# A change to a kernel

A Trainium2 kernel in raw Bass. Each change is traced through the code before it is run; then its result is given, and at the end why.

## The inputs

From the reference program:

~~~python
D_MODEL = 1024
BATCH = 1
SEQ = 256
DEPTH = 2
N_MIXERS = 2
CONV_WIDTH = 3
ATTN_GROUPS = ((128, 1), (512, 4), (2048, 16))
N_GROUPS = len(ATTN_GROUPS)
HEADS_PER_GROUP = 5
HEAD_DIM = 64
ATTN_WIDTH = N_GROUPS * HEADS_PER_GROUP * HEAD_DIM
ROPE_THETA = 10000.0
D_FF = 2816
N_EXPERTS = 8
TOP_K = 2
D_FF_EXPERT = 2816
RMS_EPS = 1e-6
N_EVEN = (DEPTH + 1) // 2
N_ODD = DEPTH // 2
GRID_W = 64
NA_HEADS = 4
SW_HEADS = 6
SW_KV_HEADS = 2
AX_HEADS = 6
AX_KV_HEADS = 2
MIX_WIDTH = (NA_HEADS + SW_HEADS + AX_HEADS) * HEAD_DIM
NA_WIN_ROWS = 8
NA_WIN_COLS = 16
SW_RADIUS = 128
BLOCK = 128
T5_BUCKETS = 32
T5_MAX_DIST = 128
FFN_HIDDEN = ((8 * D_MODEL + 3 * 256 - 1) // (3 * 256)) * 256
IN_SPLITS = (NA_HEADS * HEAD_DIM, NA_HEADS * HEAD_DIM, NA_HEADS * HEAD_DIM,
             SW_HEADS * HEAD_DIM, SW_KV_HEADS * HEAD_DIM, SW_KV_HEADS * HEAD_DIM,
             AX_HEADS * HEAD_DIM, AX_KV_HEADS * HEAD_DIM, AX_KV_HEADS * HEAD_DIM)
IN_WIDTH = sum(IN_SPLITS)
def setup_inputs(seed=0):
    out = dict(first_inputs(seed))
    for name, value in second_inputs(seed + 1).items():
        if name != "x":
            out[name + "_2"] = value
    return out
def setup_inputs(seed=0):
    import zlib
    import numpy as np
    out = dict(_drawn_inputs(seed))
    spreads = {}
    factors = {'g_attn_2': 8.0,
     'rpb_na_2': 5.952,
     'sink_sw_2': 8.0,
     't5_table_2': 7.857,
     'gq_ax_2': 8.0,
     'gk_ax_2': 8.0,
     'g_group_2': 8.0,
     'g_ffn_2': 8.0,
     'g_final_2': 5.45}
    for name, (base, spread) in spreads.items():
        noise = np.random.default_rng([zlib.crc32(name.encode()), seed]).standard_normal(out[name].shape)
        drawn = base * np.exp(spread * noise) if base else spread * noise
        out[name] = __import__('jax').numpy.asarray(drawn.astype(out[name].dtype))
    for name, factor in factors.items():
        out[name] = (out[name] * factor).astype(out[name].dtype)
    return out
~~~

## The kernel

This version passes the check below. Parts that the changes do not touch are left out, as marked.

~~~python
import math
from contextlib import ExitStack
import concourse.bass as bass
import numpy as np
from concourse import mybir
F32 = mybir.dt.float32
F32R = mybir.dt.float32r
I32 = mybir.dt.int32
U32 = mybir.dt.uint32
ALU = mybir.AluOpType
ACT = mybir.ActivationFunctionType
AXX = mybir.AxisListType.X
P = 128
S = 256
T = S // P
D = 1024
DC = D // P
# ... lines 18 to 22 left out
HD = 64
EPS = 1e-6
# ... lines 25 to 27 left out
W1 = H1 * HD
# ... lines 29 to 35 left out
UNIT = 1024
R = 11
H = 6
AHEAD = 5
LEAD = 4
KR = 96
# ... lines 42 to 52 left out
N_IN2, N_WO2, N_FFN2 = 0, 16, 24
LAYER_UNITS = N_FFN2 + FFN_UNITS
V_NORM, V_C, V_CONV, V_GA, V_GF, V_GG, V_ROWS = 0, 32, 48, 72, 88, 104, 120
# ... lines 56 to 85 left out
HEAD_ORDER = (10, 1, 0, 11, 12, 3, 2, 13, 14, 5, 4, 15, 6, 7, 8, 9)
BIASED = [h for h in HEAD_ORDER if h < 10]
# ... lines 88 to 103 left out
    for at, f in ((C_COS, np.cos), (C_SIN, np.sin)):
# ... lines 105 to 125 left out
def build(nc, g, out, ctx):
# ... lines 127 to 131 left out
    xn = sb("x_normed", [P, T, D])
# ... lines 133 to 153 left out
    ale = sb("head_weights", [P, T, H2])
    ssx = sb("sum_squares", [P, 4, 16])
# ... lines 156 to 165 left out
    qkT = mx("qkT", [P, 16, S])
# ... lines 167 to 196 left out
    ps = ctx.enter_context(nc.psum_tensor("ps", [P, 8, 512], F32))
# ... lines 198 to 212 left out
    fa, fb = Flow("A"), Flow("B")
# ... lines 214 to 239 left out
    s_ptp, s_pte, s_pv = sem("probT_in_psum"), sem("probT_out"), sem("pv_in_psum")
    s_y, s_yTp, s_yTh, s_yTl = sem("y_ready"), sem("yT_in_psum"), sem("yT_high"), sem("yT_split")
    s_mask = sem("masks_in")
    s_bin = [sem(f"bias_in{i}") for i in range(BIAS_SLOTS)]
    s_al, s_ale = sem("lse_ready"), sem("lse_exp_done")
    s_ho, s_gsq = sem("heads_scaled"), sem("group_squares_summed")
# ... lines 246 to 263 left out
    def rows_source(w, rows=P):
        v = w.rearrange("(k p) n -> p k n", p=rows)
        return lambda n: (v[:, n, :], 1, D)
    def issue_unit(eng, f, n0, k, it, src, rows=P, moe_end=0):
# ... lines 268 to 303 left out
    def split_high(eng, f, n, it=0, rows=P, width=UNIT):
# ... lines 305 to 308 left out
        eng.activation(whi[:rows, n % H, 0:width], raw[:rows, n % R, 0:width], ACT.Copy).then_inc(f.hi, 1)
    def split_low(eng, f, n, it=0, rows=P, width=UNIT):
        eng.wait_ge(f.hi, n + 1 + FFN_UNITS * it)
        eng.tensor_tensor(low[:rows, n % R, 0:width], raw[:rows, n % R, 0:width],
                          whi[:rows, n % H, 0:width].bitcast(F32), ALU.subtract).then_inc(f.lo, 1)
# ... lines 314 to 339 left out
            b = g["b_mod_2"][l:l + 1, s * 3 * D:(s + 1) * 3 * D]
        return w, b
    def norm_gain(m):
# ... lines 343 to 348 stand in the diff
            return min(at + LEAD, FFN_UNITS)
        return FFN_UNITS
    HEADS_BEFORE = [0, H1, H1 + H2]
# ... lines 352 to 362 left out
    def bias_slot(nth):
        i = nth % BIAS_SLOTS
# ... lines 365 to 367 left out
    def _(sp):
# ... lines 369 to 380 left out
        def phase(f, n0, count, src, it=0, rows=P, between=0, moe_end=0, later=0, first=0):
            for k in range(first, count):
                issue_unit(sp, f, n0, k, it, src(k), rows, moe_end)
                mods(spread(between, MOD_FFN_OVER if count == FFN_UNITS else count, k - later))
# ... lines 385 to 387 left out
        def rows_of(w, rows=P):
            v = w.rearrange("(k p) n -> p k n", p=rows)
            return lambda k: (lambda slot: [(slot[:, :], v[:, k, :])])
        sp.dma_start(x[:, :, :], g["x"].rearrange("b (t p) d -> p (b t) d", p=P)).then_inc(s_x, 16)
        mods(MOD_COLS)
        def bias_load(a, nth):
# ... lines 394 to 402 left out
            else:
                for t in range(T):
                    src = bass.AP(tensor=scratch.tensor, offset=(i - 4) * REL + P * t, ap=[[1, P], [1, S]])
                    sp.dma_start(bias_slot(nth)[:, t, :], src).then_inc(s_bin[slot], 16)
# ... lines 407 to 416 left out
        sp.wait_ge(s_pv, H1)
# ... lines 418 to 421 left out
        def experts_pass(it, e):
            phase(fa, N_MOE, FFN_UNITS,
# ... lines 424 to 433 left out
        for l in range(2):
            n0 = l * LAYER_UNITS
            phase(fb, n0 + N_IN2, 16, lambda k: blocks(g["w_in_2"][l], 512)(4 * ORDER_IN2[k // 4] + k % 4),
                  between=MOD_GATE, moe_end=N_MOE + E * FFN_UNITS + E * FFN_UNITS * more)
            ffn2 = ffn_source(g["w_gu_2"][l][:, 0:F], g["w_gu_2"][l][:, F:2 * F], g["w_down_2"][l])
            sp.wait_ge(s_rstd, 5)
# ... lines 440 to 446 stand in the diff
                for i in (2 * p, 2 * p + 1):
                    h = HEAD_ORDER[i]
                    if h < 10 and BIASED.index(h) + BIAS_SLOTS < 10:
                        sp.wait_ge(s_max, HEADS_BEFORE[1 + l] + i + 1)
                        bias_load(1 + l, BIASED.index(h) + BIAS_SLOTS)
# ... lines 452 to 454 left out
            phase(fb, n0 + N_FFN2, FFN_UNITS, ffn2, first=3,
# ... lines 456 to 463 left out
    def _(pool):
        pool.memset(vecs, 0.0).then_inc(s_vz, 1)
        pool.wait_ge(s_vz, 1)
        rows = [(V_NORM, 32, g["norm_g"].rearrange("a b (k p) -> (a b k) p", p=P)),
# ... lines 468 to 473 left out
        for i, (at, n, src) in enumerate(rows):
            pool.dma_start(vecs[at:at + n, :], src).then_inc(s_vec[i], 16)
# ... lines 476 to 519 left out
        for grp, (c0, v0) in enumerate(((4, 1280), (8, 1920))):
# ... lines 521 to 529 left out
    YT0 = [0, 5, 9]
# ... lines 531 to 534 left out
    PAIRS = [tuple(range(8)), (0, 1, 3, 4, 5, 6, 2), (0, 1, 3, 4, 5, 6, 2)]
    @block.tensor
    def _(pe):
# ... lines 538 to 545 left out
        pe.matmul(ps[0:6, 6, 0:REL], qkT[0:33, 0, 0:6], qkv[0:33, 0:REL], start=True, stop=True).then_inc(s_bz, 1)
        def sum_cols(m):
# ... lines 548 to 550 left out
            at = 2 * DC if m == 3 else 0
# ... lines 552 to 562 left out
        def normed_T(s):
# ... lines 564 to 568 left out
            for t, banks in ((0, (0, 1)), (1, (0, 1)), (0, (2,)), (1, (2,)), (0, (3,)), (1, (3,))):
                for b in banks:
# ... lines 571 to 576 left out
                    for c in (b, b + 4):
                        at = (c // 4) * S + t * P
# ... lines 579 to 581 left out
        def conv_in():
            for n in range(24):
# ... lines 584 to 591 left out
                for ci in range(4):
                    bank = 2 * (nb % 2) + ci // 2
                    dst = ps[:, bank, (ci % 2) * S:(ci % 2 + 1) * S]
                    for kk in range(2):
                        col = kk * 512 + ci * P
                        k = 2 * kpair + kk
                        wh, wl = whi[:, n % H, col:col + P], low[:, n % R, col:col + P]
# ... lines 599 to 605 stand in the diff
                high, rest = (yTh, yTl) if conv and k < 4 else (hTh, hTl)
                return product(pe, ps[:, 2 * t + half, :],
                               high[0:rows, k, t * P:(t + 1) * P], rest[0:rows, k, t * P:(t + 1) * P],
# ... lines 609 to 614 stand in the diff
                if k < chunks - 2:
                    for t in range(T):
                        if conv and k == 0 and t == 1:
                            pe.wait_ge(s_cve, 2)
                        for half in range(2):
                            last = unit(k, t, half)
# ... lines 621 to 626 stand in the diff
                        unit(chunks - 2, t, half)
                        unit(chunks - 1, t, half).then_inc(s_part, 1)
                    else:
                        unit(chunks - 2, t, half).then_inc(f.used, 1)
                        unit(chunks - 1, t, half).then_inc(f.used, 1)
        def project_in(f, n0, nblocks, width, s, q0, d0, beside):
# ... lines 633 to 652 left out
        def qk_transposes(a, first, end):
            second = a > 0
            for nth in range(first, end):
                pair = PAIRS[a][nth]
# ... lines 657 to 659 left out
                for i in range(2):
                    c = 2 * pair + i
                    for t in range(T):
                        at = i * S + t * P
# ... lines 664 to 683 left out
        def attention(a):
            second = a > 0
            heads, order = head_list(second), head_order(second)
            n, i0 = len(heads), HEADS_BEFORE[a]
            pe.wait_ge(s_qte, TRANS_BEFORE[a] + TRANS[a] // 2)
            width = QKV2 if second else QKV1
            pairs = (n + 1) // 2
            pair = lambda p: range(2 * p, min(2 * p + 2, n)) if 0 <= p < pairs else ()
            for p in range(pairs + 2):
                if p and p < pairs:
                    pe.wait_ge(s_max, i0 + 2 * p)
                for qt in range(T):
                    for i in pair(p):
                        qc, qh, kc, kh, _ = heads[order[i]]
                        nk = key_tiles(second, qt) * P
                        last = pe.matmul(ps[:, 4 + i % 2, qt * S:qt * S + nk],
                                         qkT[qh * HD:(qh + 1) * HD, qc, qt * P:(qt + 1) * P],
                                         qkT[kh * HD:(kh + 1) * HD, kc, 0:nk], start=True, stop=True)
                        if qt == T - 1:
                            last.then_inc(s_sc_ps, 1)
                for j in pair(p - 1):
                    pe.wait_ge(s_exp, i0 + j + 1)
                    if j >= 2:
                        pe.wait_ge(s_pte, i0 + j - 1)
                    for qt in range(T):
                        for kt in range(key_tiles(second, qt)):
                            at = (qt * key_tiles(second, 0) + kt) * P
                            last = pe.transpose(ps[:, 6 + j % 2, at:at + P],
                                                prob[:, j % 2, qt, kt * P:(kt + 1) * P], ident)
                    last.then_inc(s_ptp, 1)
                for j in pair(p - 2):
                    pe.wait_ge(s_pte, i0 + j + 1)
                    h = order[j]
                    v = heads[h][4]
                    left, right = beside_later(order, j)
                    for qt in range(T):
                        dst = ps[:, 2 * qt + h // 8, (h % 8 - left) * HD:(h % 8 + 1 + right) * HD]
                        nk = key_tiles(second, qt)
                        for kt in range(nk):
                            at = kt * width + v
                            last = pe.matmul(dst, probT[:, j % 2, qt * key_tiles(second, 0) + kt, :],
# ... lines 725 to 739 stand in the diff
                last.then_inc(s_yTp, 1)
        def swiglu(f, n0, step0, tiles, it=0, first=(), hooks=None, gate=None):
            units, steps = FFN_UNITS * it, STEPS * it
            for j in range(STEPS + 2):
                if j < STEPS:
                    if j == 0:
                        for sm, v in first:
# ... lines 747 to 749 left out
                    for u in range(4):
                        n = n0 + POS["gu", j, u]
                        pe.wait_ge(f.lo, n + 1 + units)
                        for t in range(tiles):
                            for kk in range(2):
                                if j == 0 and t == 0 and hooks is None:
# ... lines 756 to 765 left out
                if 1 <= j <= STEPS:
# ... lines 767 to 770 left out
                    for t in range(tiles):
                        for kk in range(FK):
                            at = kk * S + t * P
# ... lines 774 to 814 left out
        project_out(fa, N_CONV_OUT, DC, P, lambda k: (s_cyT, 1 if k < 4 else k // 2), conv=True)
# ... lines 816 to 818 left out
        swiglu(fa, N_FFN0, 0, T, gate=1)
# ... lines 820 to 828 left out
            pe.wait_ge(s_htl, HT(3))
            sum_gate(2)
        project_in(fa, N_QKV1, 6, 480, 2, 0, 0, {(1, 3): gate2, (4, 0): queries, (5, 1): keys})
# ... lines 832 to 838 stand in the diff
        pe.wait_ge(s_rws, 1)
        for c in range(DC):
            pe.wait_ge(s_htl, HT(3) + c + 1)
            pe.matmul(ps[0:2 * E, 0, 0:S], rw[:, c, :], hTh[:, c, :], start=c == 0, stop=False)
            last = pe.matmul(ps[0:2 * E, 0, 0:S], rw[:, c, :], hTl[:, c, :], start=False, stop=c == DC - 1)
        last.then_inc(s_lg, 1)
        def back(t, c0, c1):
            for c in range(c0, c1):
# ... lines 847 to 921 left out
        for l in range(2):
# ... lines 923 to 933 left out
            project_in(fb, n0 + N_IN2, 4, 512, s, q0, d0, {(3, 2): first_pairs})
            sum_gate(s)
            pe.wait_ge(s_q, 3 + l)
            qk_transposes(1 + l, 3, 6)
            pe.wait_ge(s_qa, q0 + 4)
            pe.wait_ge(s_qd, d0 + 3)
# ... lines 940 to 947 stand in the diff
            swiglu(fb, n0 + N_FFN2, l * STEPS, T, gate=s + 1)
    @block.scalar
    def _(ac):
        chain = [0]
        def link(ins):
            chain[0] += 1
            ins.then_inc(ach, 1)
            ac.wait_ge(ach, chain[0])
# ... lines 956 to 958 left out
        ac.dma_start(qkT[0:32, 0, 0:6], g["t5_table_2"]).then_inc(s_t5, 16)
# ... lines 960 to 963 left out
        ac.activation(qkT[0:6, 1:3, :].rearrange("p a b -> p (a b)")[:, 0:REL], ps[0:6, 6, 0:REL], ACT.Copy)\
            .then_inc(s_bs, 1)
        ac.wait_ge(s_bs, 1)
        ac.dma_start(scratch, qkT[0:6, 1:3, :].rearrange("p a b -> p (a b)")[:, 0:REL]).then_inc(s_bw, 16)
# ... lines 968 to 976 left out
        def hT_high(s):
            ac.wait_ge(s_mcol, s + 1)
            for c in range(DC):
# ... lines 980 to 982 left out
                if s == 3 and c >= 4:
                    ac.activation(hf[:, c, :], ps[:, 4 + c % 4, (c // 4) * S:(c // 4 + 1) * S], ACT.Identity,
                                  scale=mod_ab[:, s % 2, 0, c:c + 1], bias=mod_ab[:, s % 2, 1, c:c + 1])\
                        .then_inc(s_haw, 1)
                ac.activation(hTh[:, c, :], ps[:, 4 + c % 4, (c // 4) * S:(c // 4 + 1) * S], ACT.Identity,
                              scale=mod_ab[:, s % 2, 0, c:c + 1], bias=mod_ab[:, s % 2, 1, c:c + 1])\
                    .then_inc(s_hth, 1)
        def squares(before):
            for part in range(PARTS):
                t, half = part // 2, part % 2
                ac.wait_ge(s_res, before + part + 1)
                ac.activation(xn[:, t, half * 512:(half + 1) * 512], x[:, t, half * 512:(half + 1) * 512], ACT.Square,
                              scale=1.0 / 32, accum_out=small[:, 100 + 2 * half + t:101 + 2 * half + t])\
                    .then_inc(s_sq, 1)
        def xn_half(s):
            ac.wait_ge(s_rstd, s + 1)
            ac.activation(xn[:, 1, 0:512], x[:, 1, 0:512], ACT.Copy, scale=small[:, 3:4]).then_inc(s_xna, 1)
        def highs(f, n0, a, b, rows=P, width=UNIT):
            for k in range(a, b):
                split_high(ac, f, n0 + k, 0, rows, width)
        def swiglu(f, n0, step0, tiles, it=0, skip=0, hooks=None, opening=None):
            k = skip
            for j in range(STEPS + 2):
                while k < split_ahead(j):
                    if k == H and opening is not None:
# ... lines 1008 to 1016 left out
                if 1 <= j <= STEPS:
                    i = j - 1
                    ac.wait_ge(f.tr, step0 + i + 1 + STEPS * it)
                    ac.activation(aTh[:, i % 2, :, 0:tiles * P],
                                  ps[:, 6, :].rearrange("p (k s) -> p k s", k=FK)[:, :, 0:tiles * P], ACT.Copy)\
# ... lines 1022 to 1028 stand in the diff
            for p in range((n + 1) // 2):
                pair = range(2 * p, min(2 * p + 2, n))
                for i in pair:
                    h = order[i]
                    ac.wait_ge(s_max, i0 + i + 1)
                    for qt in range(T):
                        nk = key_tiles(second, qt) * P
                        last = ac.activation(prob[:, i % 2, qt, 0:nk], prob[:, i % 2, qt, 0:nk], ACT.Exp,
                                             bias=negm(qt, h), scale=-1.0, accum_out=sums(qt, h))
# ... lines 1038 to 1043 stand in the diff
                        ac.wait_ge(s_pv, i0 + j - 1)
                    w = (key_tiles(second, 0) + key_tiles(second, 1)) * P
                    ac.activation(probT[:, j % 2, :, :].rearrange("p a b -> p (a b)")[:, 0:w],
                                  ps[:, 6 + j % 2, 0:w], ACT.Copy).then_inc(s_pte, 1)
        def negm(qt, i):
            return xstat[:, 0, qt, i:i + 1]
# ... lines 1050 to 1065 stand in the diff
        ac.activation(rw[:, :, 0:E], rwf[:, :, :], ACT.Copy).then_inc(s_rwh, 1)
        ac.wait_ge(s_rot[0], 1)
        ac.activation(rope_cs[:, :, :, :], rope_ang[:, :, :, :], ACT.Sin).then_inc(s_rot[1], 1)
        xn_half(0)
        highs(fa, N_CONV_IN, 0, AHEAD)
# ... lines 1071 to 1073 left out
        k = AHEAD
# ... lines 1075 to 1083 left out
        def y_high(dst, c0, n, value):
            ac.wait_ge(s_cvd, value)
            ac.activation(dst, cT[:, c0 * S:(c0 + n) * S], ACT.Copy).then_inc(s_cy, 1)
# ... lines 1087 to 1100 left out
        swiglu(fa, N_FFN0, 0, T, skip=AHEAD, hooks={STEPS: lambda: mod_gate(1)})
# ... lines 1102 to 1108 left out
        for b in range(6):
# ... lines 1110 to 1116 left out
            if b >= 4:
                for pair in range(4 * (b - 4), 4 * (b - 3)):
                    ac.wait_ge(s_qtp, pair + 1)
                    src = ps[:, 4 + pair % 4, :]
                    if pair % 4 < 3:
                        ac.activation(qkT[:, 2 * pair:2 * pair + 2, :].rearrange("p a b -> p (a b)"), src, ACT.Copy)\
                            .then_inc(s_qte, 1)
                    else:
                        ac.activation(qkT[:, 2 * pair, :], src[:, 0:S], ACT.Copy)
                        ac.activation(qkT[0:HD, 2 * pair + 1, :], src[0:HD, S:2 * S], ACT.Copy).then_inc(s_qte, 1)
# ... lines 1127 to 1133 stand in the diff
        xn_half(3)
        hT_high(3)
        highs(fa, N_MOE, 0, 3)
        for t in range(T):
            ac.wait_ge(s_hb, t + 1)
            ac.activation(xn[:, t, :], ps[:, 4 + 2 * t:6 + 2 * t, :].rearrange("p a b -> p (a b)"), ACT.Copy)\
                .then_inc(s_hbe, 1)
        ac.wait_ge(s_le, 1)
        ac.activation(rt[:, 6, :, 0:1], rt[:, 5, :, 0:1], ACT.Exp).then_inc(s_lex, 1)
        ac.activation(small[:, 127:128], ident[:, 0:1], ACT.Silu)
        highs(fa, N_MOE, 3, AHEAD)
        ac.wait_ge(s_flag, 1)
        more = ac.value_load(flag[0:1, 0:1], min_val=0, max_val=1)
        def xe_high(v):
            ac.wait_ge(s_gat, v + 1)
            ac.activation(hTh[:, 0:DC, 0:P], ps[:, 2:4, :].rearrange("p a (c s) -> p (a c) s", c=4), ACT.Copy)\
# ... lines 1150 to 1180 left out
        for l in range(2):
# ... lines 1182 to 1184 left out
            if l == 0:
                junk = hf[:, :, :].rearrange("p a b -> p (a b)")
                for part in range(PARTS):
# ... lines 1188 to 1190 left out
                    ac.activation(xn[:, t, cut], x[:, t, cut], ACT.Square, scale=1.0 / 32,
                                  accum_out=small[:, 100 + 2 * half + t:101 + 2 * half + t]).then_inc(s_sq, 1)
                    ac.wait_ge(s_res, ROWS_DONE[2] + 2 * part + 2)
                    ac.activation(junk[:, part * 512:(part + 1) * 512], macc[:, t, cut], ACT.Square, scale=1.0 / 32,
                                  accum_out=small[:, 108 + 2 * half + t:109 + 2 * half + t]).then_inc(s_sq, 1)
                ac.wait_ge(s_rstd, s + 1)
                ac.activation(xn[:, 1, 0:512], macc[:, 1, 0:512], ACT.Copy, scale=small[:, 71:72]).then_inc(s_xna, 1)
# ... lines 1198 to 1204 left out
            k = AHEAD
            def transposed(first, end):
                for nth in range(first, end):
                    pair = PAIRS[1 + l][nth]
                    ac.wait_ge(s_qtp, TRANS_BEFORE[1 + l] + nth + 1)
                    ac.activation(qkT[:, 2 * pair:2 * pair + 2, :].rearrange("p a b -> p (a b)"),
                                  ps[:, 4 + nth % 4, :], ACT.Copy).then_inc(s_qte, 1)
            for b in range(4):
                while k < min(4 * (b + 1) + LEAD, 16):
                    split_high(ac, fb, n0 + N_IN2 + k)
# ... lines 1215 to 1217 left out
                ac.wait_ge(fb.used, n0 + N_IN2 + 4 * b + 4)
                c = ORDER_IN2[b]
                ac.activation(qkv[:, c * 512:(c + 1) * 512], ps[:, 2 * (b % 2), :], ACT.Copy).then_inc(s_qa, 1)
                if b == 2:
                    ac.activation(qkv[:, QKV2 + c * 512:QKV2 + (c + 1) * 512], ps[:, 2 * (b % 2) + 1, :], ACT.Copy)\
# ... lines 1223 to 1239 stand in the diff
            xn_half(s + 1)
            hT_high(s + 1)
            swiglu(fb, n0 + N_FFN2, l * STEPS, T, skip=AHEAD, hooks={STEPS: lambda: mod_gate(s + 1)})
        squares(ROWS_DONE[6])
    @block.vector
    def _(ve):
        chain = [0]
        def link(ins):
            chain[0] += 1
            ins.then_inc(dch, 1)
            ve.wait_ge(dch, chain[0])
        def rsqrt(v, y, b, w, done=None):
            link(ve.tensor_scalar(y.bitcast(I32), v.bitcast(I32), -0.5, RSQRT_SEED, ALU.mult, ALU.add))
            link(ve.scalar_tensor_tensor(out=b, in0=y, scalar=-RSQRT_D, in1=v, op0=ALU.mult, op1=ALU.mult))
            link(ve.tensor_tensor(b, b, y, ALU.mult))
            link(ve.scalar_tensor_tensor(out=y, in0=b, scalar=RSQRT_C, in1=y, op0=ALU.add, op1=ALU.mult))
            ve.tensor_scalar(w, y, 0.375, None, ALU.mult).then_inc(dch, 1)
            chain[0] += 1
            link(ve.tensor_tensor(b, y, v, ALU.mult))
            link(ve.tensor_tensor(b, b, y, ALU.mult))
            link(ve.scalar_tensor_tensor(out=b, in0=b, scalar=-10.0 / 3.0, in1=b, op0=ALU.add, op1=ALU.mult))
            last = ve.scalar_tensor_tensor(out=y, in0=b, scalar=5.0, in1=w, op0=ALU.add, op1=ALU.mult)
            if done is None:
                link(last)
            else:
                last.then_inc(done[0], 1)
                ve.wait_ge(*done)
# ... lines 1267 to 1280 left out
        c1 = 6.28125
# ... lines 1282 to 1284 left out
        link(ve.scalar_tensor_tensor(out=sin_a, in0=rope_k[:, :, :], scalar=-c1, in1=cos_a, op0=ALU.mult, op1=ALU.add))
        link(ve.scalar_tensor_tensor(out=sin_a, in0=rope_k[:, :, :], scalar=-c2, in1=sin_a, op0=ALU.mult, op1=ALU.add))
        link(ve.scalar_tensor_tensor(out=sin_a, in0=rope_k[:, :, :], scalar=-c3, in1=sin_a, op0=ALU.mult, op1=ALU.add))
# ... lines 1288 to 1293 left out
        def mods(n):
            for q in range(mod_at[0], mod_at[0] + n):
                m, gate, k, third = MOD_ORDER[q]
                if not gate and (k, third) == (0, 0):
                    ve.wait_ge(*((s_bias3, 16) if m == 3 else (s_bias, 16 * (MAIN_COLS.index(m) + 1))))
                if gate and k == 0:
                    ve.wait_ge(*((s_gbias2, 16) if m == 2 else (s_gbias, 16 * (MAIN_GATE.index(m) + 1))))
# ... lines 1301 to 1304 left out
                at = k if m < 4 else DC + k
                ve.scalar_tensor_tensor(out=acc, in0=mod_in[:, q % MOD_SLOTS, :], scalar=silu_c[:, at:at + 1],
                                        in1=acc, op0=ALU.mult, op1=ALU.add).then_inc(s_mused, 1)
            mod_at[0] += n
        def mod_cols(m):
            ve.wait_ge(s_mred, 4 if m == 2 else m + 1)
            at = 2 * DC if m == 3 else 0
            ve.scalar_tensor_tensor(out=mod_ab[:, m % 2, 0, :], in0=ps[:, 7, at + DC:at + 2 * DC], scalar=1.0,
                                    in1=norm_gain(m), op0=ALU.add, op1=ALU.mult)
            ve.tensor_copy(mod_ab[:, m % 2, 1, :], ps[:, 7, at:at + DC]).then_inc(s_mcol, 1)
        def residual(s, f=None, end=None):
            ve.wait_ge(s_mga, s + 1)
            before = ROWS_DONE[s] - PARTS
            for part in range(PARTS):
# ... lines 1319 to 1321 left out
                if f is not None:
                    if part < PARTS - 1:
                        ve.wait_ge(s_part, (PARTS - 1) * PSUM_RESIDUALS.index(s) + part + 1)
                    else:
                        ve.wait_ge(f.used, end)
                    src = ps[:, part, :]
                link(ve.tensor_tensor(xn[:, t, cut], src, gate_bc[:, cut], ALU.mult))
                ve.tensor_tensor(x[:, t, cut], x[:, t, cut], xn[:, t, cut], ALU.add).then_inc(s_res, 1)
            ve.wait_ge(s_res, before + PARTS)
        def summed_rstd(before, done=None):
# ... lines 1332 to 1335 left out
        def token_rstd(done):
            for t in range(T):
                ve.tensor_tensor_reduce(out=xn[:, t, :], in0=x[:, t, :], in1=x[:, t, :], scale=1.0, scalar=0.0,
                                        op0=ALU.mult, op1=ALU.add, accum_out=small[:, t:t + 1]).then_inc(dch, 1)
# ... lines 1340 to 1343 left out
        def norm(s, before=None):
# ... lines 1345 to 1348 left out
            ve.tensor_scalar(xn[:, 0, :], x[:, 0, :], small[:, 2:3], None, ALU.mult).then_inc(s_xn, 1)
            ve.tensor_scalar(xn[:, 1, 512:D], x[:, 1, 512:D], small[:, 3:4], None, ALU.mult).then_inc(s_xn, 1)
        def hT_low(s, whole=None, after=None):
            for c in range(DC):
# ... lines 1353 to 1358 left out
                else:
                    ve.tensor_scalar(dst, ps[:, 4 + c % 4, (c // 4) * S:(c // 4 + 1) * S],
                                     mod_ab[:, s % 2, 0, c:c + 1], mod_ab[:, s % 2, 1, c:c + 1],
                                     ALU.mult, ALU.add).then_inc(s_haf, 1)
# ... lines 1363 to 1366 left out
            ve.wait_ge(s_htl, 8 * s + DC)
        def lows(f, n0, a, b, rows=P, width=UNIT):
            for k in range(a, b):
                split_low(ve, f, n0 + k, 0, rows, width)
        def last_two(f, n0, width=UNIT):
            return {3: lambda: lows(f, n0, 3, 4, P, width), 5: lambda: lows(f, n0, 4, AHEAD, P, width)}
        def swiglu(f, n0, step0, tiles, it=0, skip=0, hooks=None, between=0, opening=None):
# ... lines 1374 to 1397 left out
        def rotate(view_a, view_b, cs, sn, shape):
# ... lines 1399 to 1408 left out
            ve.tensor_tensor(view_b, tmp[2], tmp[3], ALU.add).then_inc(dch, 1)
# ... lines 1410 to 1418 left out
        def attention(a, beside):
            second = a > 0
            order = head_order(second)
            n, i0 = len(order), HEADS_BEFORE[a]
            for p in range((n + 1) // 2):
                for i in range(2 * p, min(2 * p + 2, n)):
                    h = order[i]
                    nth = BIASED.index(h) if second and h < 10 else 0
                    slot = nth % BIAS_SLOTS
                    if second and h < 10:
                        BIN[slot][0] += 64 if h < 4 else 32
                        ve.wait_ge(s_bin[slot], BIN[slot][0])
                        if h < 4:
                            ve.wait_ge(s_max, i0 + i)
                            link(ve.scalar_tensor_tensor(
                                out=gu_silu[:, :, :].rearrange("p t (a b) -> p (t a) b", b=GW),
                                in0=bias_slot(nth).rearrange("p t (a b) -> p (t a) b", b=GW)[:, :, ::-1],
                                scalar=8.0, in1=masks[:, 0, :, :].rearrange("p t (a b) -> p (t a) b", b=GW),
                                op0=ALU.mult, op1=ALU.add))
                    ve.wait_ge(s_sc_ps, i0 + i + 1)
                    if i >= 2:
                        ve.wait_ge(s_ptp, i0 + i - 1)
                    for qt in range(T):
                        nk = key_tiles(second, qt) * P
                        if not second:
                            bias = masks[:, h // HG, qt, 0:nk]
                        elif h < 4:
                            bias = gu_silu[:, qt, 0:nk]
                        elif h < 10:
                            bias = bias_slot(nth)[:, qt, ::-1]
                        else:
                            bias = act[:, qt, 0:nk]
                        least = small[:, 16 + h:17 + h] if second and 4 <= h < 10 else 3e38
                        ins = ve.tensor_tensor_reduce(
                            out=prob[:, i % 2, qt, 0:nk], in0=ps[:, 4 + i % 2, qt * S:qt * S + nk], in1=bias,
                            scale=-0.125, scalar=least, op0=ALU.add, op1=ALU.min, accum_out=xstat[:, 0, qt, h:h + 1])
                        if qt < T - 1:
                            ins.then_inc(dch, 1)
                            chain[0] += 1
                        else:
                            ins.then_inc(s_max, 1)
                beside(p)
            ve.wait_ge(dch, chain[0])
            ve.wait_ge(s_max, i0 + n)
        def beside_heads(a, f, n0, rows=P):
            def beside(p):
                mods(HEAD_MODS[a][p])
# ... lines 1466 to 1475 stand in the diff
                    hi = hTh[0:w, c, :].bitcast(F32)
# ... lines 1477 to 1483 stand in the diff
        mods(MOD_COLS)
        ve.wait_ge(s_rwh, 1)
        ve.tensor_tensor(rw[:, :, E:2 * E], rwf[:, :, :], rw[:, :, 0:E].bitcast(F32), ALU.subtract).then_inc(s_rws, 1)
# ... lines 1487 to 1490 left out
        lows(fa, N_CONV_IN, 1, AHEAD)
        hT_low(0)
        cT = qkv[:, 2048:4096].rearrange("p (c s) -> p c s", c=DC)
        bT = qkv[:, 0:2048].rearrange("p (c s) -> p c s", c=DC)
        vT = qkT[:, :, :].rearrange("p a b -> p (a b)")[:, 0:DC * (S + 2)].rearrange("p (c s) -> p c s", c=DC)
        ve.wait_ge(s_bw, 32)
        link(ve.memset(vT[:, :, 0:2], 0.0))
        def conv_tap(tap, c0):
            for c in range(c0, c0 + 4):
# ... lines 1500 to 1522 left out
        def conv_gate(c0, n):
            ve.tensor_tensor(cT[:, c0:c0 + n, :], cT[:, c0:c0 + n, :], bT[:, c0:c0 + n, :], ALU.mult).then_inc(s_cvd, 1)
        def conv_low(dst, high, c0, n, value):
            ve.wait_ge(s_cvd, value)
            ve.wait_ge(s_cy, value)
            ve.tensor_tensor(dst, cT[:, c0:c0 + n, :], high.bitcast(F32), ALU.subtract).then_inc(s_cyT, 1)
# ... lines 1529 to 1557 left out
        hT_low(1, after=last_two(fa, N_FFN0))
        swiglu(fa, N_FFN0, 0, T, skip=AHEAD, between=2 * (MOD_GATE + MOD_COLS))
# ... lines 1560 to 1564 left out
        hT_low(2, after=last_two(fa, N_QKV1, 960))
# ... lines 1566 to 1589 left out
        for grp in range(3):
            last = ve.tensor_tensor(al[:, :, grp, :], mxs[:, :, grp, :], top, ALU.subtract)
        last.then_inc(s_al, 1)
        ve.wait_ge(s_ale, 1)
        link(ve.tensor_tensor(den, al[:, :, 0, :], sm[:, :, 0, :], ALU.mult))
        for grp in (1, 2):
            link(ve.tensor_tensor(tmp, al[:, :, grp, :], sm[:, :, grp, :], ALU.mult))
            link(ve.tensor_tensor(den, den, tmp, ALU.add))
        link(ve.reciprocal(den, den))
        for grp in range(3):
            ve.tensor_tensor(al[:, :, grp, :], al[:, :, grp, :], den, ALU.mult).then_inc(dch, 1)
        chain[0] += 3
        ve.wait_ge(dch, chain[0])
        def heads_out(a, done):
            order = head_order(a > 0)
            n = len(order)
            for b in range(2):
                h0, h1 = 8 * b, min(8 * b + 8, n)
                ve.wait_ge(s_pv, HEADS_BEFORE[a] + 1 + max(order.index(h) for h in range(h0, h1)))
                for t in range(T):
                    ve.tensor_tensor(
                        xn[:, t, h0 * HD:h1 * HD].rearrange("p (h d) -> p h d", d=HD),
# ... lines 1612 to 1618 stand in the diff
        residual(2, fa, N_MOE)
        norm(3, ROWS_DONE[1])
        ve.memset(macc[:, 0, :], 0.0)
# ... lines 1622 to 1634 left out
        i8 = table[:, C_IO:C_IO + E][:, None, :].broadcast_to((P, T, E))
# ... lines 1636 to 1638 left out
        for at, nth in ((4, 0), (7, 1)):
            last = ve.tensor_tensor(rt[:, at, :, :], i8, rt[:, 3, :, nth:nth + 1].broadcast_to((P, T, E)), ALU.is_equal)
        link(last)
        ve.tensor_tensor(rt[:, 0, :, :], rt[:, 4, :, :], rt[:, 7, :, :], ALU.add).then_inc(s_msk, 1)
# ... lines 1643 to 1646 left out
        link(ve.scalar_tensor_tensor(out=rank[:, :, 0:E], in0=ps[:, 1, 2 * E:4 * E].rearrange("p (t e) -> p t e", t=T),
                                     scalar=1000.0, in1=rt[:, 0, :, :], op0=ALU.add, op1=ALU.mult))
# ... lines 1649 to 1656 left out
        def xe_low(v):
            ve.wait_ge(s_xeh, v + 1)
            ve.tensor_tensor(hTl[:, 0:DC, 0:P], ps[:, 2:4, :].rearrange("p a (c s) -> p (a c) s", c=4),
                             hTh[:, 0:DC, 0:P].bitcast(F32), ALU.subtract).then_inc(s_xel, 1)
# ... lines 1661 to 1727 left out
        for part in range(PARTS):
# ... lines 1729 to 1733 left out
            ve.tensor_tensor(x[:, t, cut], x[:, t, cut], xn[:, t, cut], ALU.add).then_inc(s_res, 1)
# ... lines 1735 to 1737 left out
        for l in range(2):
            n0 = l * LAYER_UNITS
            s = 4 + 2 * l
            if l == 0:
# ... lines 1742 to 1750 left out
                ve.tensor_scalar(xn[:, 0, :], macc[:, 0, :], small[:, 70:71], None, ALU.mult).then_inc(s_xn, 1)
                ve.tensor_scalar(xn[:, 1, 512:D], macc[:, 1, 512:D], small[:, 71:72], None, ALU.mult).then_inc(s_xn, 1)
# ... lines 1753 to 1792 left out
            for b in range(4):
# ... lines 1794 to 1798 left out
                if b != 2:
                    ve.wait_ge(fb.used, n0 + N_IN2 + 4 * b + 4)
# ... lines 1801 to 1803 left out
                if b == 1:
                    axial_norm_and_rope()
                    for grp, c in ((0, 1152), (1, 1792)):
                        for t in range(T):
                            at = 2 * QKV2 + (grp * T + t) * P
                            for i in range(2):
                                last = ve.tensor_copy(qkv[:, at + i * HD:at + (i + 1) * HD],
                                                      qkv[:, t * QKV2 + c + (1 - i) * HD:t * QKV2 + c + (2 - i) * HD])
                    last.then_inc(s_q, 1)
            ve.wait_ge(s_mask, 16 * (2 + l))
            attention(1 + l, beside_heads(1 + l, fb, n0 + N_WO2))
            ve.tensor_tensor(ale[:, :, 0:6], xstat[:, 0, :, 4:10], sinks[:, l, :][:, None, :].broadcast_to((P, T, 6)),
                             ALU.add).then_inc(s_al, 1)
# ... lines 1817 to 1836 stand in the diff
            residual(s, fb, n0 + N_FFN2)
            norm(s + 1, ROWS_NORMED if l == 0 else ROWS_DONE[5])
            mod_cols(s + 1)
            hT_low(s + 1, after=last_two(fb, n0 + N_FFN2))
            swiglu(fb, n0 + N_FFN2, l * STEPS, T, skip=AHEAD, between=MOD_GATE + (MOD_COLS if l == 0 else 0))
            if l == 0:
                lows(fb, n0 + LAYER_UNITS + N_IN2, 0, 3)
            residual(s + 1, fb, n0 + LAYER_UNITS)
# ... lines 1845 to 1849 left out
_INS = ["x", "c", "positions", "mod_w", "mod_b", "norm_g", "conv_w_in", "conv_w", "conv_w_out", "ffn_w_gate",
        "ffn_w_up", "ffn_w_down", "attn_w_qkv", "attn_w_o", "router_w", "moe_w_gate", "moe_w_up", "moe_w_down",
        "final_g", "c_2", "w_mod_2", "b_mod_2", "g_attn_2", "w_in_2", "rpb_na_2", "sink_sw_2", "t5_table_2",
        "gq_ax_2", "gk_ax_2", "g_group_2", "w_o_2", "g_ffn_2", "w_gu_2", "w_down_2", "g_final_2"]
# ... lines 1854 to 1868 left out
~~~

## The check

Each version is built for the chip and then run in the instruction-level simulator with its race detector on. The run must end, and the outputs must be finite and agree with the reference within bounds. A version can fail by a data race, a semaphore race, a deadlock, NaN or inf, wrong values, a read of memory that it has not written, or a refusal by the build. The simulator fills memory that was never written with NaN and refuses most reads of bytes that still belong to an earlier tile.

## Change 1, to the kernel above

~~~diff
--- before.py
+++ after.py
@@ -343,6 +343,9 @@
         at = V_NORM + 8 * m if m < 4 else (V_GA, V_GF)[(m - 4) % 2] + 8 * ((m - 4) // 2)
         return cols[:, at:at + DC]
     GROUPS = ((0, 256), (256, 640), (640, 1024))
+    G_AT = (0, 4, 2)
+    Y_PAIRS = [(0, 1, 2, 3, 4), (0, 3, 1, 2), (0, 3, 1, 2)]
+    Y_CHUNK = lambda a, c: 2 * Y_PAIRS[a][c // 2] + c % 2
     def split_ahead(j):
         if j <= STEPS:
             at = POS["gu", j, 3] + 1 if j < STEPS else POS["down", STEPS - 2, 0]
@@ -440,7 +443,7 @@
             sp.wait_ge(s_max, HEADS_BEFORE[1 + l])
             for nth in range(BIAS_SLOTS):
                 bias_load(1 + l, nth)
-            phase(fb, n0 + N_WO2, 8, rows_of(g["w_o_2"][l]))
+            phase(fb, n0 + N_WO2, 8, lambda k: rows_of(g["w_o_2"][l])(Y_CHUNK(1 + l, k)))
             mods(HEAD_MODS[1 + l][0] + HEAD_MODS[1 + l][1])
             phase(fb, n0 + N_FFN2, 3, ffn2)
             for p in range(H2 // 2):
@@ -599,7 +602,7 @@
                         last = product(pe, dst, wh, wl, hTh[:, k, :], hTl[:, k, :],
                                        start=(k == 0 and ci % 2 == 0), stop=k == DC - 1, skip_group_check=True)
                 last.then_inc(fa.used, 1)
-        def project_out(f, n0, chunks, rows, ready, conv=False):
+        def project_out(f, n0, chunks, rows, ready, conv=False, free=None, beside=None):
             yTh, yTl = (v[:, :, :, :].rearrange("p a k s -> p (a k) s") for v in (aTh, aTl))
             def unit(k, t, half):
                 n = n0 + k
@@ -609,6 +612,8 @@
                                whi[0:rows, n % H, half * 512:(half + 1) * 512],
                                low[0:rows, n % R, half * 512:(half + 1) * 512],
                                start=k == 0, stop=k == chunks - 1)
+            if free is not None:
+                pe.wait_ge(*free)
             for k in range(chunks):
                 pe.wait_ge(f.lo, n0 + k + 1)
                 pe.wait_ge(*ready(k))
@@ -621,6 +626,8 @@
                     last.then_inc(f.used, 1)
                 if conv and k == 2:
                     sum_gate(0)
+                if beside is not None and k == 1:
+                    beside()
             for t in range(T):
                 for half in range(2):
                     if (t, half) != (T - 1, 1):
@@ -725,15 +732,14 @@
                                              qkv[:, at - left * HD:at + (1 + right) * HD],
                                              start=kt == 0, stop=kt == nk - 1)
                     last.then_inc(s_pv, 1)
-        def y_transposes(a):
+        def y_transposes(a, first, end):
             w = KR if a == 0 else P
-            chunks = W1 // KR if a == 0 else DC
-            for pair in range(chunks // 2):
+            for pair in range(first, end):
                 pe.wait_ge(s_y, Y_BEFORE[a] + Y_READY[a][pair])
                 if pair >= 4:
                     pe.wait_ge(s_yTl, 2 * YT0[a] + 2)
                 for i in range(2):
-                    c = 2 * pair + i
+                    c = Y_CHUNK(a, 2 * pair + i)
                     for t in range(T):
                         at = i * S + t * P
                         last = pe.transpose(ps[0:w, 4 + pair % 4, at:at + P], xn[:, t, c * w:(c + 1) * w], ident)
@@ -832,7 +838,7 @@
         pe.wait_ge(s_qa, 6)
         pe.wait_ge(s_qd, 6)
         attention(0)
-        y_transposes(0)
+        y_transposes(0, 0, 5)
         project_out(fa, N_WO1, W1 // KR, KR, lambda k: (s_yTl, k + 1))
         sum_gate(3)
         normed_T(3)
@@ -940,8 +946,9 @@
             qk_transposes(1 + l, 6, 7)
             pe.wait_ge(s_mga, s + 1)
             attention(1 + l)
-            y_transposes(1 + l)
-            project_out(fb, n0 + N_WO2, DC, P, lambda k: (s_yTl, 2 * YT0[1 + l] + k + 1))
+            y_transposes(1 + l, 0, 2)
+            project_out(fb, n0 + N_WO2, DC, P, lambda k: (s_yTl, 2 * YT0[1 + l] + k + 1),
+                        free=(s_ho, 8 * (l + 1)), beside=lambda: y_transposes(1 + l, 2, 4))
             sum_cols(s + 1)
             normed_T(s + 1)
             first_ht = HT(s + 1)
@@ -1022,7 +1029,7 @@
                         .then_inc(f.ath, 1)
                 if hooks is not None and j in hooks:
                     hooks[j]()
-        def attention(a, f, n_out, rows=P):
+        def attention(a, f, n_out, rows=P, ending=None):
             second = a > 0
             order = head_order(second)
             n, i0 = len(order), HEADS_BEFORE[a]
@@ -1038,6 +1045,8 @@
                     last.then_inc(s_exp, 1)
                 if p < AHEAD:
                     split_high(ac, f, n_out + p, 0, rows)
+                if p == (n - 1) // 2 and ending is not None:
+                    ending()
                 for j in pair:
                     ac.wait_ge(s_ptp, i0 + j + 1)
                     if j >= 2:
@@ -1050,16 +1059,15 @@
         def sums(qt, i):
             return xstat[:, 1, qt, i:i + 1]
         YP0 = YT0
-        def yT_high(a):
+        def yT_high(a, first, end):
             w = KR if a == 0 else P
-            chunks = W1 // KR if a == 0 else DC
-            for c in range(chunks):
+            for c in range(first, end):
                 ac.wait_ge(s_yTp, YP0[a] + c // 2 + 1)
                 src = ps[0:w, 4 + (c // 2) % 4, (c % 2) * S:(c % 2 + 1) * S]
                 if a == 0:
                     ac.activation(hTh[0:w, c, :], src, ACT.Copy).then_inc(s_yTh, 1)
                 else:
-                    gcol = V_GG + 8 * (a - 1) + c
+                    gcol = V_GG + 8 * (a - 1) + Y_CHUNK(a, c)
                     ac.activation(hTh[0:w, c, :], src, ACT.Copy, scale=cols[:, gcol:gcol + 1]).then_inc(s_yTh, 1)
         ac.dma_start(rwf[:, :, :], g["router_w"][0].rearrange("(k p) e -> p k e", p=P)).then_inc(s_rw, 16)
         ac.wait_ge(s_rw, 16)
@@ -1127,7 +1135,7 @@
         attention(0, fa, N_WO1, KR)
         ac.wait_ge(s_al, 1)
         ac.activation(ale[:, :, 0:H1], ale[:, :, 0:H1], ACT.Exp, scale=-1.0).then_inc(s_ale, 1)
-        yT_high(0)
+        yT_high(0, 0, W1 // KR)
         highs(fa, N_WO1, AHEAD, W1 // KR, KR)
         squares(ROWS_DONE[1])
         mod_gate(3)
@@ -1223,17 +1231,23 @@
                         .then_inc(s_qc, 1)
             mod_gate(s)
             transposed(3, 7)
-            attention(1 + l, fb, n0 + N_WO2)
-            ac.wait_ge(s_al, 2 + l)
-            ac.activation(ale[:, :, 0:6], ale[:, :, 0:6], ACT.Exp).then_inc(s_ale, 1)
-            for nth, (out_of, t, grp) in enumerate(((1, 0, 0), (2, 1, 0), (3, 0, 1), (3, 0, 2), (4, 1, 1))):
+            def group_square(t, grp, scaled):
                 c0, c1 = GROUPS[grp]
-                ac.wait_ge(s_ho, 4 * l + out_of)
-                ac.activation(qkT[:, 4 + 2 * nth:6 + 2 * nth, :].rearrange("p a b -> p (a b)")[:, 0:c1 - c0],
-                              xn[:, t, c0:c1], ACT.Square, scale=(c1 - c0) ** -0.5, accum_out=ssx[:, 0, 2 * grp + t:2 * grp + t + 1])\
-                    .then_inc(s_gsq, 1)
-            yT_high(1 + l)
-            highs(fb, n0 + N_WO2, AHEAD, 8)
+                ac.wait_ge(s_ho, 8 * l + scaled)
+                ac.activation(qkT[:, 4 * grp + 2 * t:4 * grp + 2 * t + 2, :].rearrange("p a b -> p (a b)")[:, 0:c1 - c0],
+                              xn[:, t, c0:c1], ACT.Square, scale=(c1 - c0) ** -0.5,
+                              accum_out=ssx[:, 0, G_AT[grp] + t:G_AT[grp] + t + 1]).then_inc(s_gsq, 1)
+            def sink_and_last_group():
+                ac.wait_ge(s_al, 2 + l)
+                ac.activation(ale[:, :, 0:6], ale[:, :, 0:6], ACT.Exp).then_inc(s_ale, 1)
+                for t in range(T):
+                    group_square(t, 2, 1 + t)
+            attention(1 + l, fb, n0 + N_WO2, ending=sink_and_last_group)
+            group_square(0, 1, 7)
+            yT_high(1 + l, 0, 4)
+            highs(fb, n0 + N_WO2, AHEAD, AHEAD + 2)
+            yT_high(1 + l, 4, 8)
+            highs(fb, n0 + N_WO2, AHEAD + 2, 8)
             highs(fb, n0 + N_FFN2, 0, 3)
             squares(ROWS_NORMED if l == 0 else ROWS_DONE[5])
             highs(fb, n0 + N_FFN2, 3, AHEAD)
@@ -1466,10 +1480,9 @@
                 if 1 <= p <= AHEAD:
                     split_low(ve, f, n0 + p - 1, 0, rows)
             return beside
-        def yT_low(a):
+        def yT_low(a, first, end):
             w = KR if a == 0 else P
-            chunks = W1 // KR if a == 0 else DC
-            for pair in range(chunks // 2):
+            for pair in range(first, end):
                 ve.wait_ge(s_yTh, 2 * YT0[a] + 2 * pair + 2)
                 for c in (2 * pair, 2 * pair + 1):
                     src = ps[0:w, 4 + pair % 4, (c % 2) * S:(c % 2 + 1) * S]
@@ -1477,7 +1490,7 @@
                     if a == 0:
                         ve.tensor_tensor(hTl[0:w, c, :], src, hi, ALU.subtract).then_inc(s_yTl, 1)
                     else:
-                        gcol = V_GG + 8 * (a - 1) + c
+                        gcol = V_GG + 8 * (a - 1) + Y_CHUNK(a, c)
                         ve.scalar_tensor_tensor(out=hTl[0:w, c, :], in0=src, scalar=cols[:, gcol:gcol + 1], in1=hi,
                                                 op0=ALU.mult, op1=ALU.subtract).then_inc(s_yTl, 1)
         ve.wait_ge(s_sc, 1)
@@ -1612,7 +1625,7 @@
                         ps[:, 2 * t + b, 0:(h1 - h0) * HD].rearrange("p (h d) -> p h d", d=HD),
                         ale[:, t, h0:h1][:, :, None].broadcast_to((P, h1 - h0, HD)), ALU.mult).then_inc(done, 1)
         heads_out(0, s_y)
-        yT_low(0)
+        yT_low(0, 0, W1 // KR // 2)
         for k in range(AHEAD, W1 // KR):
             split_low(ve, fa, N_WO1 + k, 0, KR)
             mods(spread(WO1_MODS, W1 // KR - AHEAD, k - AHEAD))
@@ -1817,20 +1830,48 @@
             ve.wait_ge(s_ale, 2 + l)
             link(ve.tensor_tensor(xstat[:, 1, :, 4:10], xstat[:, 1, :, 4:10], ale[:, :, 0:6], ALU.add))
             link(ve.reciprocal(ale[:, :, :], xstat[:, 1, :, :]))
-            heads_out(1 + l, s_ho)
-            ve.wait_ge(s_ho, 4 * (l + 1))
-            c0, c1 = GROUPS[2]
-            link(ve.tensor_tensor_reduce(out=qkT[:, 0:2, :].rearrange("p a b -> p (a b)")[:, 0:c1 - c0],
-                                         in0=xn[:, 1, c0:c1], in1=xn[:, 1, c0:c1], scale=1.0 / (c1 - c0), scalar=0.0,
-                                         op0=ALU.mult, op1=ALU.add, accum_out=ssx[:, 0, 5:6]))
-            ve.wait_ge(s_gsq, 5 * (l + 1))
-            link(ve.tensor_scalar(ssx[:, 0, 0:6], ssx[:, 0, 0:6], EPS, None, ALU.add))
-            rsqrt(ssx[:, 0, 0:6], ssx[:, 1, 0:6], ssx[:, 2, 0:6], ssx[:, 3, 0:6])
-            for i, (c0, c1) in enumerate(GROUPS):
+            def heads_scaled(h0, h1):
+                last = max(HEAD_ORDER.index(h) for h in range(h0, h1))
+                ve.wait_ge(s_pv, HEADS_BEFORE[1 + l] + 1 + last)
                 for t in range(T):
-                    ve.tensor_scalar(xn[:, t, c0:c1], xn[:, t, c0:c1], ssx[:, 1, 2 * i + t:2 * i + t + 1], None,
-                                     ALU.mult).then_inc(s_y, 1)
-            yT_low(1 + l)
+                    at = (h0 % 8) * HD
+                    ve.tensor_tensor(
+                        xn[:, t, h0 * HD:h1 * HD].rearrange("p (h d) -> p h d", d=HD),
+                        ps[:, 2 * t + h0 // 8, at:at + (h1 - h0) * HD].rearrange("p (h d) -> p h d", d=HD),
+                        ale[:, t, h0:h1][:, :, None].broadcast_to((P, h1 - h0, HD)), ALU.mult).then_inc(s_ho, 1)
+            def group_square(t, grp):
+                c0, c1 = GROUPS[grp]
+                return ve.tensor_tensor_reduce(
+                    out=qkT[:, 4 * grp + 2 * t:4 * grp + 2 * t + 2, :].rearrange("p a b -> p (a b)")[:, 0:c1 - c0],
+                    in0=xn[:, t, c0:c1], in1=xn[:, t, c0:c1], scale=1.0 / (c1 - c0), scalar=0.0,
+                    op0=ALU.mult, op1=ALU.add, accum_out=ssx[:, 0, G_AT[grp] + t:G_AT[grp] + t + 1])
+            def group_roots(a, b):
+                link(ve.tensor_scalar(ssx[:, 0, a:b], ssx[:, 0, a:b], EPS, None, ALU.add))
+                rsqrt(ssx[:, 0, a:b], ssx[:, 1, a:b], ssx[:, 2, a:b], ssx[:, 3, a:b])
+            def group_normed(grp):
+                c0, c1 = GROUPS[grp]
+                for t in range(T):
+                    at = G_AT[grp] + t
+                    ve.tensor_scalar(xn[:, t, c0:c1], xn[:, t, c0:c1], ssx[:, 1, at:at + 1], None, ALU.mult)\
+                        .then_inc(s_y, 1)
+            heads_scaled(10, 16)
+            heads_scaled(0, 4)
+            ve.wait_ge(s_ho, 8 * l + 4)
+            link(group_square(0, 0))
+            link(group_square(1, 0))
+            heads_scaled(4, 8)
+            ve.wait_ge(s_gsq, 3 * l + 2)
+            group_roots(0, 4)
+            group_normed(0)
+            heads_scaled(8, 10)
+            ve.wait_ge(s_ho, 8 * l + 8)
+            link(group_square(1, 1))
+            group_normed(2)
+            yT_low(1 + l, 0, 2)
+            ve.wait_ge(s_gsq, 3 * l + 3)
+            group_roots(4, 6)
+            group_normed(1)
+            yT_low(1 + l, 2, 4)
             for k in range(AHEAD, 8 + 3):
                 split_low(ve, fb, n0 + N_WO2 + k)
                 mods(spread(WO2_MODS, 6, k - AHEAD))
~~~

### Trace

1. The hunks in order.
- `G_AT`, `Y_PAIRS`, `Y_CHUNK`: new `ssx` columns and a chunk order.
- SP: `w_o_2` unit k loads row block `Y_CHUNK(1+l, k)`.
- PE `project_out`: `free` wait at entry, `beside()` after k == 1; banks 0-3.
- PE `y_transposes(a, first, end)`: source chunk through `Y_CHUNK`; banks 4-7, `s_y`, `s_yTp`. Layer calls become (0,2), then (2,4) inside `project_out`.
- ACT `attention`: `ending()` at the last p, before the `probT` copies. `yT_high` takes a range and a remapped gain column.
- ACT layer: sink Exp and group-2 squares move into `ending`; scratch outputs in `qkT` chunks `4*grp+2*t`; `s_ho`, `s_gsq`, `s_al`, `s_ale`.
- DVE `yT_low`: range, remapped gain.
- DVE layer: four `heads_scaled` calls, three DVE squares, two `group_roots`, `group_normed` in order 0, 2, 1.

2. Chunk order. For a > 0, `Y_CHUNK` gives 0,1,6,7,2,3,4,5. The weight unit k, the transpose source for slot k and the gain column `V_GG + 8*(a-1) + Y_CHUNK(a, c)` all use this map, and `hTh[:, k]` is indexed by slot, so the contraction pairs match. For a == 0 the map is the identity over 10 chunks.

3. Counters, layer l. `s_ho`: heads 10-15 give 1,2; heads 0-3 give 3,4; heads 4-7 give 5,6; heads 8-9 give 7,8; base `8*l`. ACT's `group_square(t, 2, 1+t)` reads columns 640:1024 after value 1 (t=0) and 2 (t=1). `group_square(0, 1, 7)` reads 256:640 at t=0 after value 7, which covers 5 and 7. `s_gsq` rises 3 per layer: 1,2 are group 2 (`ssx` columns 2,3), 3 is group 1 t=0 (column 4). `group_roots(0, 4)` follows `3*l+2` and the two linked squares of columns 0,1; `group_roots(4, 6)` follows `3*l+3` and `link(group_square(1, 1))` for column 5. Each counter has a single incrementing engine.

4. `s_y` readiness. The increments now mean: 1,2 group 0; 3,4 group 2; 5,6 group 1. Positions 0-3 read columns 0:256, 768:1024, 256:512, 512:768, and need 2, 4, 6, 6. `Y_READY` is defined in lines left out and is untouched by the diff. The old code normed groups 0,1,2 and read pairs 0:256, 256:512, 512:768, 768:1024, whose least needs were also 2, 4, 6, 6. Since the old version passes, `Y_READY` is at least those values, and `y_transposes` indexes it by position, so no early read arises.

5. Could a larger `Y_READY` deadlock? `yT_low(1+l, 0, 2)` blocks DVE after 4 increments until positions 0 and 1 are transposed. Progress needs `Y_READY[1] <= 4`; with step 4 that means exactly 4. The table is not printed, so this point stays open.

6. Does `ending` deadlock? At p = 7 ACT has run the Exps of i = 14, 15, then waits `s_al >= 2+l`. DVE raises it after its `attention`, whose last PE wait is `s_ptp >= i0+14`, needing only `s_exp` to 14 and `s_pte` to 12, both given earlier. ACT then waits `s_ho >= 1`, so DVE needs `s_pv >= i0+12` (head 15 is index 11). PV of j = 10, 11 needs `s_pte >= i0+12`, given at ACT p = 5. ACT then copies j = 14, 15 after `s_ptp`, which PE gives at p = 8 after `s_exp >= i0+16` and `s_pte >= i0+14`. No cycle.

7. Reciprocal input. `reciprocal(ale, xstat[:, 1])` reads all 16 sums. It follows `ve.wait_ge(s_ale, 2+l)`, and the `s_ale` Exp stands after the last `accum_out=sums` Exp on ACT's FIFO queue, so the sums of heads 8, 9 are covered by that increment.

8. PSUM banks of the PV results. Head h lands in bank `2*qt + h//8`. Heads 0-7 use banks 0, 2; heads 8-15 use banks 1, 3. PV order by index: j=10 head 4, j=11 head 15, j=12 head 6, j=13 head 7, j=14 head 8, j=15 head 9. The removed `heads_out` waited per bank: b=0 on `1 + index(7)` = 14, b=1 on `1 + index(9)` = 16, that is, after the last write into each bank.

9. `heads_scaled(10, 16)`: `last` = 11, wait `s_pv >= i0+12`, reads `ps[:, 2*t+1, 128:512]`, banks 1 and 3, all 128 partitions. PE still has j = 14, 15 to write: `dst = ps[:, 2*qt + 1, (h%8 - left)*HD:(h%8+1+right)*HD]`. The byte overlap depends on `beside_later`, which is left out; the bank is shared in any case. The Trainium skill, PSUM — Partial Sum Buffer, states that a TensorE write and a VectorE read in one bank and quadrant collide even on disjoint columns. Is there an order? PE waits `s_pte >= i0+15` before j = 14. That increment comes from ACT's copy, which now stands after `ending()`. `ending()` waits `s_ho >= 8*l+1` and `8*l+2`, raised on completion of both DVE reads. So both reads finish before the head-8 matmul starts. This one closes through ACT.

10. `heads_scaled(0, 4)`: indices 2,1,6,5, wait `s_pv >= i0+7`, reads banks 0, 2, columns 0:256. The last writers of those banks are j = 12, 13 (heads 6, 7). The only PV wait DVE has passed is `i0+12`, which covers j up to 11. PE's order at p = 8: transposes of j = 14, 15 (after `s_exp >= i0+15`, `i0+16`), then PV j = 12, 13 after `s_pte >= i0+13`, `i0+14`, raised at ACT p = 6. Do those matmuls precede the DVE read? DVE knows `s_ale`, raised by ACT after its p = 7 Exps. ACT's PV waits before that point are `s_pv >= i0+j-1` for j ≤ 13, at most `i0+12`. Nothing puts j = 12, 13 before the read.

11. The reverse order: PV j = 12 waits on no value that follows `s_ho` 3 or 4; ACT has waited only for 2, and only after `s_pte` 14. So PE's writes to banks 0, 2 (columns 384:512, plus any `left`/`right` extension) and DVE's reads of columns 0:256 of the same banks are unordered. In time: after the last Exp, PE does the four transposes of j = 15 and eight PV matmuls, while DVE needs the sink Exp, an add, a reciprocal and two 384-wide multiplies first. Overlap is plausible but not certain; the lack of an order holds on every schedule.

12. Later reads. `heads_scaled(4, 8)` waits `i0+14`, after the last write to banks 0, 2. `heads_scaled(8, 10)` waits `i0+16`. `project_out` rewrites banks 0-3 only after `free=(s_ho, 8*(l+1))`.

13. Banks 4-7. Positions 2, 3 write banks 6, 7 after `s_y` 6, which follows `s_pv` 16 and hence `s_pte` 16. DVE reads a pair's bank after both ACT copies (`2*pair+2`). Positions 0, 1 write banks 4, 5, whose last score reads ended at `s_max >= i0+16`.

14. Scratch in `qkT`. Chunks: DVE 0-1, 2-3, 6-7; ACT 4-5, 8-9, 10-11; all disjoint. PE's last `qkT` read is the i = 15 score, complete before `s_max` 16, which both writers have passed.

15. Weight flow. k = 0, 1 need lows 1, 2, split in `beside`. `beside()` waits `s_y` 6, which DVE reaches after `yT_low(0, 2)`. ACT's highs 5, 6 reuse slot 0 for n = 6 after `used` of k = 0, reached before `beside()`. Then `yT_high(4, 8)` follows `s_yTp`; k = 4 proceeds. No cycle.

16. Weighing. Values and counters agree; the `Y_READY` point stays unseen. The riskiest access is `heads_scaled(0, 4)` reading banks 0 and 2 with only `s_pv >= i0+12` behind it, while heads 6 and 7 are still written into those banks. No line closes it, whereas the old code waited for 14. A PSUM bank conflict in the first layer is forecast, with the reservation that the bytes themselves are probably disjoint.

Verdict before the run: it fails with a data race (chance of passing: 42 in 100).

### Result

The version failed with a data race.

~~~text
PsumBankConflict: PSUM bank conflict (core 0): DVE READ(ps) and the earlier PE WRITE(ps) both use PSUM bank 0, partitions 0-31, and nothing orders them: the earlier instruction is PE instruction #6271 and engine DVE is only synchronized with PE instructions through #6257.
Prior Instruction I-7780 :  PE Matmult out=[dt.float32@ps_set+448:[[4096, 128], [1, 64]]] in=[dt.float32@qkv_set+3392:[[5760, 128], [1, 64]], dt.float32@prob_set+1664:[[2048, 128], [1, 128]]] start_tensor_calc=False stop_tensor_calc=True tile_size=(128, 128) tile_position=(0, 0) 
Current Instruction I-16367 : DVE TensorTensor wait:S[pv_in_psum]>=22 out=[dt.float32@x_normed_set:[[2048, 128], [1, 256]]] in=[dt.float32@ps_set:[[4096, 128], [1, 256]], dt.float32@head_weights_set:[[32, 128], [1, 4], [0, 64]]] op=AluOpType.mult  update:S[heads_scaled]++1
~~~

## Trying a fix

Steps 10 and 11 found this. The DVE wait `pv_in_psum >= 22` is `i0+7` of `heads_scaled(0, 4)`; the prior PE Matmult at `ps+448` is head 7, j = 13, in bank 0. The wait must cover that bank's last PV write, value `i0+14`.

~~~diff
--- before.py
+++ after.py
@@ -1832,5 +1832,5 @@
             link(ve.reciprocal(ale[:, :, :], xstat[:, 1, :, :]))
             def heads_scaled(h0, h1):
-                last = max(HEAD_ORDER.index(h) for h in range(h0, h1))
+                last = max(HEAD_ORDER.index(h) for h in range(h0, 8 if h0 < 8 else h1))
                 ve.wait_ge(s_pv, HEADS_BEFORE[1 + l] + 1 + last)
                 for t in range(T):
~~~

`heads_scaled(0, 4)` now waits for `i0+14`, the last PV write into banks 0 and 2; the other three waits keep 12, 14 and 16. PE reaches j = 12, 13 on `s_pte` values given at p = 6, so the longer wait closes no cycle. Banks 1 and 3 stay ordered through `ending()`. The left-out `Y_READY` and a second fault hidden behind the first remain the risks; both look small. Chance of passing: 87 in 100.

The patched version passed the check.

The run confirms that the longer wait removes the bank conflict, with the loop over both layers ending. It was not run on a chip. The patch cures the fault: it orders the read after every PV write into banks 0 and 2. The "must" before the patch is too strict: it would also do to order the PV writes of heads 6 and 7 after the read, as the writes of heads 8 and 9 are ordered after the read of banks 1 and 3. It gives up the overlap of the heads 0-3 scaling with the PV matmuls of heads 6 and 7, and leaves the wait of `heads_scaled(4, 8)` redundant. The early scaling of heads 10-15 stays.

## Why change 1 failed

The deciding rule, stated in the message and in the Trainium skill, PSUM — Partial Sum Buffer, is that two engines must be ordered per bank and quadrant, not per address. Before the change `heads_out` protected these lines: it waited on the last of all eight heads.

A chip would be harmed whenever the accesses overlap in time (not run): that page reports a collision error and mostly wrong reads, even on disjoint columns.

The trace in hindsight. Steps 10 and 11 decided it, with the true cause.

Step 15 misnames the unit and the slot. Unit k = 6 does reuse the `whi` slot of unit k = 0, but in the first layer these are n = 22 and n = 16, so `n % H` is slot 4, not slot 0. Its conclusion stands.

The result settles step 16's reservation: disjoint columns still conflict. Steps 4 and 5 rested on the left-out `Y_READY`; the patched version keeps those waits and ends in the simulator. Steps 9 and 11 left the written columns open, since `beside_later` is left out; the message shows head 7 written 64 wide, with no extension, and does not show the columns of heads 8 and 9. Step 9's closure through ACT follows from the printed waits. The patched version adds no other order for banks 1 and 3, and it passed with the race detector on, which agrees with that closure.

To carry over. When a PSUM evacuation is split so that part of a bank is read earlier, check that every TensorE write into that bank and quadrant is ordered either before the read or after it, not only the writes of the columns being read. The early read of banks 1 and 3 is safe although its wait does not cover their last write, because the later writes wait for it through ACT.
